# A change to a kernel

A Trainium2 kernel in Tile. Each change is traced through the code before it is run; then its result is given, and at the end why.

## The inputs

From the reference program:

~~~python
D_MODEL = 1024
BATCH = 1
SEQ = 1024
DEPTH = 1
MIX_WIDTH = D_MODEL
FOX_WIDTH = MIX_WIDTH // 2
FOX_HEAD_DIM = 64
FOX_HEADS = FOX_WIDTH // FOX_HEAD_DIM
GLA_WIDTH = MIX_WIDTH - FOX_WIDTH
GLA_HEADS = 4
GLA_VAL_DIM = GLA_WIDTH // GLA_HEADS
GLA_KEY_DIM = GLA_VAL_DIM // 2
GLA_KEY_WIDTH = GLA_HEADS * GLA_KEY_DIM
GLA_GATE_RANK = 16
GLA_GATE_TEMP = 16.0
GLA_CHUNK = 64
Q_BLOCK = 128
D_FF = ((8 * D_MODEL // 3 + 255) // 256) * 256
LN_EPS = 1e-5
RMS_EPS = 1e-6
N_MOD = 6
DEEPNORM_ALPHA = (2.0 * DEPTH) ** 0.25
DEEPNORM_BETA = (8.0 * DEPTH) ** -0.25
IN_SPLITS = [
    FOX_WIDTH,
    FOX_WIDTH,
    FOX_WIDTH,
    FOX_HEADS,
    GLA_KEY_WIDTH,
    GLA_KEY_WIDTH,
    GLA_WIDTH,
    GLA_GATE_RANK,
    GLA_WIDTH,
]
IN_WIDTH = sum(IN_SPLITS)
kernel_name = "hymba_fox_gla_deepnorm_adaln_layer"
_drawn_inputs = setup_inputs
def setup_inputs(seed: int = 0) -> dict:
    key = jax.random.key(seed)
    ks = jax.random.split(key, 17)
    f32 = jnp.float32
    nrm = lambda k, shape, s: (jax.random.normal(k, shape, f32) * s)
    return {
        "x": nrm(ks[0], (BATCH, SEQ, D_MODEL), 1.0),
        "c": nrm(ks[1], (BATCH, D_MODEL), 1.0),
        "w_c": nrm(ks[2], (D_MODEL, N_MOD * D_MODEL), 0.3 * D_MODEL ** -0.5),
        "b_c": nrm(ks[3], (N_MOD * D_MODEL,), 0.02),
        "w_in": nrm(ks[4], (D_MODEL, IN_WIDTH), D_MODEL ** -0.5),
        "b_f": nrm(ks[5], (FOX_HEADS,), 0.1),
        "w_a2": nrm(ks[6], (GLA_GATE_RANK, GLA_KEY_WIDTH), GLA_GATE_RANK ** -0.5),
        "b_a": nrm(ks[7], (GLA_KEY_WIDTH,), 0.1),
        "g_gla": 1.0 + nrm(ks[8], (GLA_WIDTH,), 0.02),
        "w_o": nrm(ks[9], (MIX_WIDTH, D_MODEL), DEEPNORM_BETA * MIX_WIDTH ** -0.5),
        "ln1_g": 1.0 + nrm(ks[10], (D_MODEL,), 0.02),
        "ln1_b": nrm(ks[11], (D_MODEL,), 0.02),
        "w_gate": nrm(ks[12], (D_MODEL, D_FF), D_MODEL ** -0.5),
        "w_up": nrm(ks[13], (D_MODEL, D_FF), D_MODEL ** -0.5),
        "w_down": nrm(ks[14], (D_FF, D_MODEL), DEEPNORM_BETA * D_FF ** -0.5),
        "ln2_g": 1.0 + nrm(ks[15], (D_MODEL,), 0.02),
        "ln2_b": nrm(ks[16], (D_MODEL,), 0.02),
    }
def setup_inputs(seed=0):
    import zlib
    import numpy as np
    out = dict(_drawn_inputs(seed))
    spreads = {}
    factors = {'b_f': 27.486,
     'b_a': 4.432,
     'g_gla': 21.652,
     'ln1_g': 2.77,
     'ln1_b': 2.673,
     'ln2_g': 23.059,
     'ln2_b': 23.18}
    for name, (base, spread) in spreads.items():
        noise = np.random.default_rng([zlib.crc32(name.encode()), seed]).standard_normal(out[name].shape)
        drawn = base * np.exp(spread * noise) if base else spread * noise
        out[name] = jnp.asarray(drawn.astype(out[name].dtype))
    for name, factor in factors.items():
        out[name] = (out[name] * factor).astype(out[name].dtype)
    return out
~~~

## The kernel

This version passes the check below. Parts that the changes do not touch are left out, as marked.

~~~python
from contextlib import ExitStack, nullcontext
import concourse.bass as bass
import concourse.tile as tile
from concourse import bass_utils, mybir
from concourse.masks import make_identity
from concourse._compat import with_exitstack
F32 = mybir.dt.float32
F32R = mybir.dt.float32r
U8 = mybir.dt.uint8
I32 = mybir.dt.int32
AF = mybir.ActivationFunctionType
ALU = mybir.AluOpType
P = 128
D = 1024
S = 1024
NK = D // P
NT = S // P
FOX_H = 8
GLA_H = 4
GATE_TEMP = 16.0
D_FF = 2816
NF = D_FF // P
LN_EPS = 1e-5
RMS_EPS = 1e-6
ALPHA = 2.0 ** 0.25
C_FQ, C_FK, C_FV, C_FF = 0, 512, 1024, 1536
C_GQ, C_GK, C_GV, C_GA, C_GR = 1544, 1800, 2056, 2568, 2584
# ... lines 28 to 49 left out
):
# ... lines 51 to 53 left out
    cp = ctx.enter_context(tc.tile_pool(name="consts", bufs=1))
    wp = ctx.enter_context(tc.tile_pool(name="weights", bufs=3))
    sp = ctx.enter_context(tc.tile_pool(name="slots", bufs=1))
    mp = ctx.enter_context(tc.tile_pool(name="small", bufs=2))
    psum1 = ExitStack()
    pp = psum1.enter_context(tc.tile_pool(name="psum_a", bufs=1, space=bass.MemoryType.PSUM))
    dp = ctx.enter_context(tc.tile_pool(name="scratch", bufs=1, space=bass.MemoryType.DRAM))
    uid = [0]
    def nm(s):
        uid[0] += 1
        return f"{s}_{uid[0]}"
    def slot(i, shape=(1024,), dt=F32, name="t"):
        return sp.tile([P, *shape], dt, tag=f"s{i}", name=nm(name))
    def bank(tag, name="ps"):
        return pp.tile([P, 512], F32, tag=tag, name=nm(name))
    def wide(tag, name="pw"):
        return pp.tile([P, 1024], F32, tag=tag, name=nm(name))
    def wtile(kind, shape, dt):
        return wp.tile([P, *shape], dt, tag=kind, name=nm(kind))
    def split(dst_hi, dst_lo, src):
        nc.scalar.copy(dst_hi, src)
        return nc.vector.tensor_tensor(dst_lo, src, dst_hi.bitcast(F32), op=ALU.subtract).ins
    def load_split(shape, src):
        raw = wtile("raw", shape, F32)
        nc.sync.dma_start(raw, src)
        hi = wtile("hi", shape, F32R)
        lo = wtile("lo", shape, F32R)
        split(hi, lo, raw)
        return hi, lo
    def mm3(ps, lh, ll, rh, rl, start, stop):
        nc.tensor.matmul(ps, lh, rh, start=start, stop=False)
        nc.tensor.matmul(ps, lh, rl, start=False, stop=False)
        nc.tensor.matmul(ps, ll, rh, start=False, stop=stop)
    ident = cp.tile([P, P], F32, name="ident")
    make_identity(nc, ident)
    ones = cp.tile([P, 1], F32, name="ones")
    nc.vector.memset(ones, 1.0)
    ones_r = cp.tile([P, 1], F32R, name="ones_r")
    nc.vector.tensor_copy(ones_r, ones)
    half_neg = cp.tile([P, 4], F32, name="half_neg")
# ... lines 94 to 99 left out
    cols = cp.tile([P, 56], F32, name="cols")
# ... lines 101 to 104 left out
    vcol = cp.tile([P, 24], F32, name="vcol")
    mcol = cp.tile([P, 6, 8], F32, name="mcol")
    cmask_f = mp.tile([P, P], F32, tag="mh", name="cmask_f", bufs=1)
# ... lines 108 to 111 left out
    cmask = cp.tile([P, P], U8, name="cmask")
# ... lines 113 to 116 left out
    CHUNKS = ((0, 1), (1, 1), (2, 2), (4, 2), (6, 2))
# ... lines 118 to 121 left out
        ts_ = []
# ... lines 123 to 130 left out
    def load_x(ci):
        j0, nj = CHUNKS[ci]
        w = nj * P
        tper = 8 // nj
        ts_ = []
        for g in range(nj):
            t = slot(28 + 2 * (ci % 2) + g, (tper, w), name="xb")
            nc.sync.dma_start(
                t, xr[g * tper * P : (g + 1) * tper * P, j0 * P : j0 * P + w].rearrange("(t p) n -> p t n", p=P)
            )
            ts_.append(t)
        return ts_
    def load_w(j):
        raw = wtile("raw", (384,), F32)
        nc.sync.dma_start(raw, w_in[j * P : (j + 1) * P, C_GQ : C_GQ + 384])
        return raw
    last = {}
    def after(key):
        return tc.issue_after(last[key]) if key in last else nullcontext()
# ... lines 150 to 156 left out
            wh = wtile("hi", (384,), F32R)
            wl = wtile("lo", (384,), F32R)
# ... lines 159 to 161 left out
        acc = slot((37, 32)[ci % 2], (2, w), name="macc")
# ... lines 163 to 212 left out
        for j, wh, wl, hi, lo in res:
# ... lines 214 to 258 left out
    def pbank(n=4):
        pb[0] += 1
        return bank(f"b{pfirst[0] + pb[0] % n}", "acc")
    def load_feat(col):
        return load_split((NK, P), w_in[:, col : col + P].rearrange("(k p) n -> p k n", p=P))
    def proj_half(w, dst, h, scale, nb):
        hs = slice(h * 512, (h + 1) * 512)
        ps = pbank(nb)
        for k in range(NK):
            mm3(ps, w[0][:, k, :], w[1][:, k, :], uh[k][:, hs], ul[k][:, hs], k == 0, k == NK - 1)
        if scale == 1.0:
            nc.scalar.copy(dst[:, hs], ps)
        else:
            nc.scalar.mul(dst[:, hs], ps, scale)
    def proj_feat(col, dst, scale, nb):
        w = load_feat(col)
        for h in range(2):
            proj_half(w, dst, h, scale, nb)
# ... lines 277 to 295 left out
    grow_d = dp.tile([4, D], F32, name="grow_d")
    def mod_rest(m):
        acc = slot(28 + m % 2, name="wacc")
# ... lines 299 to 310 left out
        hi = slot(37, dt=F32R, name="ah")
        lo = slot(35, dt=F32R, name="al")
# ... lines 313 to 325 left out
    def mod_cols():
        rows = wtile("raw", (P,), F32)[0:16]
        nc.sync.dma_start(rows, grow_d[1:3, :].rearrange("m (k p) -> (m k) p", p=P))
        ps = bank("b7", "mcs")
        nc.tensor.transpose(ps[:, 0:16], rows, ident[0:16, 0:16])
        nc.vector.tensor_tensor(mcol[:, 2, :], ps[:, 0:8], cols[:, 24:32], op=ALU.add)
        nc.vector.scalar_tensor_tensor(mcol[:, 3, :], ps[:, 8:16], 1.0, cols[:, 32:40], op0=ALU.add, op1=ALU.add)
        nc.vector.tensor_tensor(mcol[:, 4, :], vcol[:, 16:24], mcol[:, 3, :], op=ALU.mult)
        nc.vector.tensor_tensor(mcol[:, 4, :], mcol[:, 2, :], mcol[:, 4, :], op=ALU.add)
        nc.vector.tensor_tensor(mcol[:, 5, :], mcol[:, 3, :], vcol[:, 8:16], op=ALU.mult)
# ... lines 336 to 338 left out
    ga_tok = cp.tile([P, NT, 16], F32, tag="tok", name="ga_tok")
    def gv_t(t):
        return gv[t // 2][:, t % 2, :]
    def evac_gv0(t, ps):
        nc.scalar.copy(gv_t(t)[:, 0:264], ps[:, 0:264])
    def evac_gv1(t, ps):
        nc.scalar.copy(gv_t(t)[:, 264:512], ps[:, 0:248])
        nc.scalar.copy(ga_tok[:, t, :], ps[:, 248:264])
# ... lines 347 to 353 left out
    def gr_t(t):
        return gr[t // 2][:, t % 2, :]
    def evac_gr(h):
        def f(t, ps):
            nc.scalar.activation(gr_t(t)[:, h * 256 : (h + 1) * 256], ps[:, 0:256], AF.Silu)
            if h == 1:
                nc.gpsimd.tensor_tensor(gr_t(t), gr_t(t), ggb, op=ALU.mult)
        return f
# ... lines 362 to 365 left out
    def log_sigmoid(pss, bias, t0, t1, t2, n=P):
        for h in range(2):
            hs = slice(h * 512, (h + 1) * 512)
            nc.vector.tensor_scalar(t0[0:n, hs], pss[h][0:n, :], bias, 0.0, op0=ALU.add, op1=ALU.min)
            nc.scalar.activation(t1[0:n, hs], pss[h][0:n, :], AF.Abs, bias=bias, scale=1.0)
        nc.scalar.activation(t1[0:n], t1[0:n], AF.Exp, scale=-1.0)
        nc.vector.tensor_scalar(t2[0:n], t1[0:n], 1.0, None, op0=ALU.add)
        nc.vector.scalar_tensor_tensor(t1[0:n], t2[0:n], 1.0, t1[0:n], op0=ALU.subtract, op1=ALU.subtract)
        nc.scalar.activation(t2[0:n], t2[0:n], AF.Ln)
        nc.vector.tensor_tensor(t0[0:n], t0[0:n], t2[0:n], op=ALU.subtract)
        nc.vector.tensor_tensor(t0[0:n], t0[0:n], t1[0:n], op=ALU.add)
    wa2 = slot(36, (256,), dt=F32R, name="wa2")[0:80]
    m1 = cp.tile([P, 512], F32, tag="m1", name="m1")
    nc.gpsimd.memset(wa2.bitcast(F32), 0.0)
    wa2f = wtile("raw", (256,), F32)[0:16]
# ... lines 381 to 384 left out
    rmask = cp.tile([P, S], F32, tag="c4b", name="rmask")
    nc.gpsimd.memset(rmask, 1.0)
    nc.gpsimd.memset(rmask.rearrange("p (n t) -> p n t", t=64)[:, :, 0:1], 0.0)
    gbuf = cp.tile([P, 1024], F32, tag="c4a", name="gbuf")
# ... lines 389 to 391 left out
    ssq = cp.tile([P, 2, NT, 2], F32, name="ssq")
    rms = cp.tile([P, 2, NT, 2], F32, name="rms")
    dec = cp.tile([P, 2, 16], F32, name="dec")
    dec12 = cp.tile([P, 2, 8], F32, name="dec12")
    gaT = cp.tile([80, S], F32R, tag="c4c", name="gaT")
# ... lines 397 to 401 left out
        hs = slice(h * 512, (h + 1) * 512)
# ... lines 403 to 405 left out
    def ch(t, i):
        return t.rearrange("p (n c t) -> p n c t", c=2, t=64)[:, :, i, :]
    gtmp = []
    for p in range(2):
        gtmp.append([slot(i, name="gt") for i in ((30, 31, 33), (28, 29, 32))[p]])
# ... lines 411 to 420 left out
        bl = t1.rearrange("p (n t) -> p n t", t=64)[:, :, 63:64]
# ... lines 422 to 445 left out
    def gla_pair(p, n):
# ... lines 447 to 468 left out
        if n < NT - 1:
            kt = bank("b6", "kt")
            nc.tensor.transpose(kt[:, 0:P], gk[p][:, ns], ident)
            kts = mp.tile([P, P], F32, tag="kts", name=nm("kts"))
# ... lines 473 to 481 left out
        sq = mp.tile([P, P], F32, tag="mh", name=nm("sq"), bufs=1)
# ... lines 483 to 494 left out
    FQ_SLOT = {0: (34, 35), 1: (36, 37), 2: (28, 29), 3: (30, 31)}
# ... lines 496 to 503 left out
                def f(w=w, col=col, dst=dst, scale=scale, h=h):
                    if not w:
                        w.append(load_feat(col))
                    proj_half(w[0], dst, h, scale, 2)
# ... lines 508 to 520 left out
    pp = ctx.enter_context(tc.tile_pool(name="psum_b", bufs=1, space=bass.MemoryType.PSUM))
    pfirst[0] = 2
    fv = [slot(16 + i, (2, 512), name="fv") for i in range(4)]
    ff_tok = cp.tile([P, NT, 8], F32, tag="tok", name="ff_tok")
    def fv_t(t):
        return fv[t // 2][:, t % 2, :]
    def evac_fv0(t, ps):
        nc.scalar.copy(fv_t(t)[:, 0:264], ps[:, 0:264])
    def evac_fv1(t, ps):
        nc.scalar.copy(fv_t(t)[:, 264:512], ps[:, 0:248])
        nc.scalar.copy(ff_tok[:, t, :], ps[:, 248:256])
    proj_tok(C_FV, 264, 2, evac_fv0)
    proj_tok(C_FV + 264, 256, 2, evac_fv1)
    bf = cp.tile([8, 1], F32, name="bf")
# ... lines 535 to 537 left out
        ps = bank(f"b{h}", "fps")
# ... lines 539 to 541 left out
    f0, f1, f2 = slot(30, name="f0"), slot(31, name="f1"), cp.tile([P, S], F32, tag="c4b", name="f2")
# ... lines 543 to 546 left out
    nd = cp.tile([40, S], F32R, tag="c4a", name="nd")
    nc.scalar.copy(nd[0:8], f1[0:8])
    nc.vector.tensor_tensor(nd[32:40], f1[0:8], nd[0:8].bitcast(F32), op=ALU.subtract)
    smask = cp.tile([P, S], F32, tag="c4b", name="smask")
# ... lines 551 to 556 left out
    def gla_transposed(h):
        if not ogh:
            for i in range(4):
                ogh.append(slot(2 * i, dt=F32R, name="ogh"))
                ogl.append(slot(2 * i + 1, dt=F32R, name="ogl"))
        hs = slice(h * 512, (h + 1) * 512)
        for k in range(4):
            ps = bank(f"b{k % 2}", "ogt")
            for t in range(4):
                nc.tensor.transpose(ps[:, t * P : (t + 1) * P], gr_t(4 * h + t)[:, k * P : (k + 1) * P], ident)
            split(ogh[k][:, hs], ogl[k][:, hs], ps)
    rp_d = dp.tile([S, D], F32, name="rp_d")
    gm = wtile("raw", (D,), F32)
    nc.sync.dma_start(gm, grow_d[0, :].partition_broadcast(P))
    xbuf = cp.tile([P, 2, 512], F32, tag="c4c", name="xbuf")
    xlast = cp.tile([P, 512], F32, tag="m1", name="xlast")
    wo_g = {}
    xt, yt = [], []
    def wo_load(r0, h, slots=None):
        raw = wtile("raw", (2, 512), F32)
        hs = slice(h * 512, (h + 1) * 512)
        nc.sync.dma_start(raw, w_o[r0 : r0 + 256, hs].rearrange("(k p) n -> p k n", p=P))
        for k in range(2):
            nc.gpsimd.tensor_tensor(raw[:, k, :], raw[:, k, :], gm[:, hs], op=ALU.mult)
        if slots is None:
            hi, lo = wtile("hi", (2, 512), F32R), wtile("lo", (2, 512), F32R)
        else:
            hi, lo = [slot(i, (2, 512), dt=F32R, name="wo") for i in slots]
        split(hi, lo, raw)
        return hi, lo
    def x_load(n):
        if n < 2 * NT:
            h, t = divmod(n, NT)
            b = xbuf[:, n % 3, :] if n % 3 < 2 else xlast
            nc.sync.dma_start(b, xr[t * P : (t + 1) * P, h * 512 : (h + 1) * 512])
            xt.append(b)
    def x_store():
        if yt:
            h, t, b = yt.pop()
            nc.sync.dma_start(rp_d[t * P : (t + 1) * P, h * 512 : (h + 1) * 512], b)
    def woproj_gla(h, t):
        if h not in wo_g:
            wo_g[h] = [wo_load(512 + g * 256, h) for g in range(2)]
        n = h * NT + t
        if n == 0:
            x_load(0)
            x_load(1)
        ts = slice(t * P, (t + 1) * P)
        ps = bank("b3", "yg")
        for k in range(4):
            wh, wl = wo_g[h][k // 2]
            ins = nc.tensor.matmul(ps, ogh[k][:, ts], wh[:, k % 2, :], start=k == 0, stop=False)
            if k == 0:
                last["yg"] = ins.ins
            nc.tensor.matmul(ps, ogh[k][:, ts], wl[:, k % 2, :], start=False, stop=False)
            ins = nc.tensor.matmul(ps, ogl[k][:, ts], wh[:, k % 2, :], start=False, stop=k == 3)
        with after("yg"):
            x_store()
        b = xt[n]
        nc.vector.scalar_tensor_tensor(b, b, ALPHA, ps, op0=ALU.mult, op1=ALU.add)
        yt.append((h, t, b))
        with tc.issue_after(ins.ins):
            x_load(n + 2)
    stk = {}
    def new_stack(par, slots):
        a1, b1, a2, b2 = [slot(i, dt=F32R, name="stk") for i in slots]
        z = 64 - 64 * par
        nc.gpsimd.memset(a2[z : z + 64].bitcast(F32), 0.0)
        nc.gpsimd.memset(b2[z : z + 64].bitcast(F32), 0.0)
        nc.gpsimd.memset(a2[z : z + 2].bitcast(F32), 1.0)
        nc.gpsimd.memset(b2[z : z + 4].bitcast(F32), -1.0)
        stk[par] = (a1, a2, b1, b2)
    def fox_stack(h):
        par = h % 2
        fq, fk = fqk[h // 2]
        a1, a2, b1, b2 = stk[par]
        r = slice(64 * par, 64 * par + 64)
        o = slice(64 - 64 * par, 128 - 64 * par)
        z = 64 - 64 * par
        nc.gpsimd.tensor_scalar(a1[r], fq[r], 1.0, 1.0, op0=ALU.mult, op1=ALU.mult)
        nc.gpsimd.tensor_scalar(b1[r], fk[r], 1.0, 1.0, op0=ALU.mult, op1=ALU.mult)
        nc.vector.tensor_tensor(a1[o], fq[r], a1[r].bitcast(F32), op=ALU.subtract)
        nc.vector.tensor_tensor(b2[r], fk[r], b1[r].bitcast(F32), op=ALU.subtract)
        nc.sync.dma_start(a2[r].bitcast(F32), a1[r].bitcast(F32))
        nc.sync.dma_start(b1[o].bitcast(F32), b1[r].bitcast(F32))
# ... lines 642 to 644 left out
    PSLOT = (10, 11, 12, 13, 14, 15, 34, 35)
    OS = ((26, 27), (36, 37), (28, 29), (30, 31))
    pcount = [0]
    tcount = [0]
    def fox_scores(hp, i):
        n = (2 * i + 2) * P
        ps_ = []
        for j in range(2):
            for par in range(2):
                a1, a2, b1, b2 = stk[par]
                qb = 2 * i + j
                qs = slice(qb * P, (qb + 1) * P)
                nk = (qb + 1) * P
                sc = wide(f"w{par}", "sc")
                for c0 in range(0, n, 512):
                    cs = slice(c0, min(c0 + 512, n))
                    nc.tensor.matmul(sc[:, cs], a1[:, qs], b1[:, cs], start=True, stop=False)
                    lastsc[(hp, i)] = nc.tensor.matmul(sc[:, cs], a2[:, qs], b2[:, cs], start=False, stop=True)
                t = slot(PSLOT[pcount[0] % len(PSLOT)], name="pr")
                pcount[0] += 1
                sm = mp.tile([P, 4], F32, tag="sm", name=nm("sm"), bufs=8)
                nc.vector.tensor_tensor_reduce(
                    t[:, 0:nk], sc[:, 0:nk], smask[:, S - nk : S], op0=ALU.add, op1=ALU.min,
                    scale=-1.0, scalar=3e38, accum_out=sm[:, 0:1],
                )
# ... lines 670 to 679 left out
    def fox_values(hp, i, ps_):
        pv = bank("b2", "pv")
        for kk in range(i + 1):
            pt = slot(24 + tcount[0] % 2, (2, 512), name="pt")
            tcount[0] += 1
            for par in range(2):
                tr = bank(f"b{par}", "tr")
                for a in range(2):
                    for j in range(2):
                        nc.tensor.transpose(
                            tr[:, a * 256 + j * P : a * 256 + (j + 1) * P],
                            ps_[2 * j + par][:, (2 * kk + a) * P : (2 * kk + a + 1) * P],
                            ident,
                        )
                nc.scalar.copy(pt[:, par, :], tr)
            for a in range(2):
                kb = 2 * kk + a
                for par in range(2):
                    h = 2 * hp + par
                    nc.tensor.matmul(
                        pv[64 * par : 64 * par + 64, 0:256],
                        fv_t(kb)[:, 64 * h : 64 * h + 64],
                        pt[:, par, a * 256 : (a + 1) * 256],
                        start=kb == 0,
                        stop=kb == 2 * i + 1,
                    )
        qs = slice(i * 256, (i + 1) * 256)
        split(ofh[hp][:, qs], ofl[hp][:, qs], pv[:, 0:256])
    ofh, ofl = [], []
    new_stack(0, (20, 21, 22, 23))
# ... lines 710 to 717 left out
    def tmp512(name):
        tc2[0] += 1
        return cp.tile([P, 512], F32, tag=("c4a", "c4b")[tc2[0] % 2], name=nm(name))
    def bcast(i, v, name):
        t = slot(i, name=name)
        nc.sync.dma_start(t, v.partition_broadcast(P))
        return t
    def ln_stats(r, half, bs):
        nc.vector.bn_stats(bs[:, half, :], r[:, half * 512 : (half + 1) * 512])
    def ln_scale(bs):
        mv = mp.tile([P, 4], F32, tag="mv", name=nm("mv"), bufs=4)
        nc.vector.bn_aggr(mv[:, 0:2], bs)
        nc.vector.tensor_scalar(mv[:, 1:2], mv[:, 1:2], LN_EPS, None, op0=ALU.add)
        nc.gpsimd.tensor_tensor(mv[:, 2:3], mv[:, 1:2], half_neg[:, 0:1], op=ALU.pow)
        return mv
    def new_bs(n=2):
        return mp.tile([P, n, 6], F32, tag="bs", name=nm("bs"), bufs=4)
    z_d = dp.tile([S, D], F32, name="z_d")
    XS = ((0, 1, 2, 3), (20, 21, 22, 23))
    def mixer_loads(half):
        rt = []
        for q in range(4):
            t = 4 * half + q
            r = slot(XS[half][q], name="r")
            nc.sync.dma_start(r, rp_d[t * P : (t + 1) * P, :])
            rt.append(r)
        return rt
    def mixer_weights(half, h):
        return [
            wo_load(g * 256, h, (10 + 2 * g, 11 + 2 * g) if (half, h) == (1, 1) else None) for g in range(2)
        ]
    UNIT_BANKS = {1: ("b3",), 2: ("b3", "w0", "w1"), 3: ("b2", "b3")}
    ybank = [0]
    def mixer_units(half, rt):
        bs = [new_bs() for q in range(4)]
        wf = {}
        def unit(h, q, nb):
            hs = slice(h * 512, (h + 1) * 512)
            if h not in wf:
                wf[h] = mixer_weights(half, h)
            ts = slice((4 * half + q) * P, (4 * half + q + 1) * P)
            r = rt[q]
            ybank[0] += 1
            tag = UNIT_BANKS[nb][ybank[0] % len(UNIT_BANKS[nb])]
            ps = wide(tag, "yo")[:, 0:512] if tag[0] == "w" else bank(tag, "yo")
            for k in range(4):
                wh, wl = wf[h][k // 2]
                nc.tensor.matmul(ps, ofh[k][:, ts], wh[:, k % 2, :], start=k == 0, stop=False)
                nc.tensor.matmul(ps, ofh[k][:, ts], wl[:, k % 2, :], start=False, stop=False)
                last["yo"] = nc.tensor.matmul(ps, ofl[k][:, ts], wh[:, k % 2, :], start=False, stop=k == 3).ins
            nc.vector.tensor_tensor(r[:, hs], r[:, hs], ps, op=ALU.add)
            ln_stats(r, h, bs[q])
            if h == 1:
                mv = ln_scale(bs[q])
                nc.vector.scalar_tensor_tensor(
                    mv[:, 3:4], mv[:, 0:1], -1.0, mv[:, 2:3], op0=ALU.mult, op1=ALU.mult
                )
                nc.scalar.activation(r, r, AF.Identity, bias=mv[:, 3:4], scale=mv[:, 2:3])
                nc.sync.dma_start(z_d[ts, :], r)
        return [(lambda nb, h=h, q=q: unit(h, q, nb)) for h in range(2) for q in range(4)]
    NJ = NK // 2
    A1_F = (14, 15, 34, 35)
    A1_HL = ((8, 9), (16, 17), (18, 19), (32, 33))
    S_HL = ((0, 1, 2, 24, 10), (11, 12, 13, 26, 27), (28, 29, 30, 31, 36), (20, 21, 22, 23, 37))
    opnd = {}
    def u2_rows(rt, k, dst, tag):
        ps = bank(tag, "u2p")
        for q in range(4):
            nc.tensor.transpose(ps[:, q * P : (q + 1) * P], rt[q][:, k * P : (k + 1) * P], ident)
        nc.scalar.activation(dst, ps, AF.Identity, bias=mcol[:, 4, k : k + 1], scale=mcol[:, 5, k : k + 1])
    af = []
    def first_operands(rt):
        ops = []
        for j in range(NJ):
            t = slot(A1_F[j], (2, 512), name="af")
            for a in range(2):
                u2_rows(rt, j + NJ * a, t[:, a, :], f"b{a}")
            hi = slot(A1_HL[j][0], (2, 512), dt=F32R, name="a1h")
            lo = slot(A1_HL[j][1], (2, 512), dt=F32R, name="a1l")
            split(hi, lo, t)
            af.append(t)
            ops.append((hi, lo))
        for a, name in ((0, "A11"), (1, "A12")):
            opnd[name] = [(h[:, a, :], l[:, a, :]) for h, l in ops]
    def put(ops, name, i, src):
        t = slot(i, (2, 512), dt=F32R, name=name.lower())
        last["lo"] = split(t[:, 0, :], t[:, 1, :], src)
        ops[name].append((t[:, 0, :], t[:, 1, :]))
    def second_rows(rt):
        xs = []
        for j in range(NJ):
            if j < 3:
                x2 = cp.tile([P, 2, 512], F32, tag=("c4a", "c4b", "c4c")[j], name=nm("x2"))
            else:
                x2 = wtile("raw", (2, 512), F32)
            xs.append(x2)
        for j in range(NJ):
            for a in range(2):
                u2_rows(rt, j + NJ * a, xs[j][:, a, :], ("b0", "b1", "b2", "b3")[2 * (j % 2) + a])
        return xs
    def second_operands(xs):
        ops = {n: [] for n in ("A22", "S1", "S2", "S3", "S4")}
        def stage(name, i, out, x, y, op, key):
            with after(key):
                for j in range(NJ):
                    if op is None:
                        ins = None
                    else:
                        ins = nc.vector.tensor_tensor(out(j), x(j), y(j), op=op)
                        last["s" + name] = ins.ins
                    put(ops, name, S_HL[j][i], out(j))
        a11, a12 = (lambda j: af[j][:, 0, :]), (lambda j: af[j][:, 1, :])
        a21, a22 = (lambda j: xs[j][:, 0, :]), (lambda j: xs[j][:, 1, :])
        stage("S3", 0, a11, a11, a21, ALU.subtract, "t")
        stage("S1", 1, a21, a21, a22, ALU.add, "sS3")
        stage("A22", 4, a22, None, None, None, "sS1")
        stage("S2", 2, a22, a22, a11, ALU.subtract, "lo")
        stage("S4", 3, a12, a12, a22, ALU.subtract, "sS2")
        opnd.update(ops)
    def load_gate(f):
        g = wtile("raw", (NK, P), F32)
        nc.sync.dma_start(g, w_gate[:, f * P : (f + 1) * P].rearrange("(k p) n -> p k n", p=P))
        return g
    def load_up(f):
        u = wtile("raw", (NK, P), F32) if f == 0 else slot((4, 5)[f % 2], (NK, P), name="u")
        nc.sync.dma_start(u, w_up[:, f * P : (f + 1) * P].rearrange("(k p) n -> p k n", p=P))
        return u
    def first_weights(g, w, slots=None):
        if slots is None:
            gh, gl = wtile("hi", (2, NJ, P), F32R), wtile("lo", (2, NJ, P), F32R)
        else:
            gh, gl = [slot(i, (2, NJ, P), dt=F32R, name="b1") for i in slots]
        split(gh.rearrange("p a k n -> p (a k) n"), gl.rearrange("p a k n -> p (a k) n"), g)
        w["B11"], w["B21"] = (gh[:, 0], gl[:, 0]), (gh[:, 1], gl[:, 1])
    def sum_weights(f, g, u, w):
        b = slot((3, 25)[f % 2], (2, NJ, P), dt=F32R, name="b22")
        split(b[:, 0], b[:, 1], u[:, NJ:NK])
        w["B22"] = (b[:, 0], b[:, 1])
        nc.vector.tensor_tensor(g[:, 0:NJ], u[:, 0:NJ], g[:, 0:NJ], op=ALU.subtract)
        nc.vector.tensor_tensor(u[:, 0:NJ], u[:, NJ:NK], u[:, 0:NJ], op=ALU.subtract)
        nc.vector.tensor_tensor(u[:, NJ:NK], u[:, NJ:NK], g[:, 0:NJ], op=ALU.subtract)
        nc.vector.tensor_tensor(g[:, NJ:NK], g[:, NJ:NK], u[:, NJ:NK], op=ALU.subtract)
        for raw, n0, n1 in ((u, "T3", "T2"), (g, "T1", "T4")):
            h, l = wtile("hi", (NK, P), F32R), wtile("lo", (NK, P), F32R)
            last["t"] = split(h, l, raw)
            w[n0], w[n1] = (h[:, 0:NJ], l[:, 0:NJ]), (h[:, NJ:NK], l[:, NJ:NK])
    def product(ps, w, a, start):
        for j in range(NJ):
            wh, wl = w[0][:, j, :], w[1][:, j, :]
            ah, al = a[j]
            for i, (x, y) in enumerate(((wh, ah), (wh, al), (wl, ah))):
                nc.tensor.matmul(
                    ps, x, y, start=start and j == 0 and i == 0, stop=j == NJ - 1 and i == 2,
                    skip_group_check=not start,
                )
    h_d = [dp.tile([2, P, S], F32, name=f"h_d{i}") for i in range(NF // 2)]
    def group_parts(f, w):
        par = f % 2
        if par == 0:
            c11s[0] = wide(f"w{f // 2 % 2}", "gu")
        c11 = c11s[0][:, par * 512 : (par + 1) * 512]
        st_ = {}
        def p1():
            product(c11, w["B11"], opnd["A11"], True)
        def p2():
            if f == 2:
                st_["p1"] = cp.tile([P, 512], F32, tag="m1", name="p1c")
            else:
                st_["h"] = slot(6 + par, (2, 512), name="hf")
                st_["p1"] = st_["h"][:, 0, :]
            nc.scalar.copy(st_["p1"], c11)
            product(c11, w["B21"], opnd["A12"], False)
        def p754():
            if f == 2:
                st_["h"] = slot(6 + par, (2, 512), name="hf")
            h = st_["h"]
            x_ = st_["x"] = bank("b0", "gx")
            product(x_, w["T3"], opnd["S3"], True)
            nc.scalar.copy(h[:, 1, :], x_)
            y_ = st_["y"] = bank("b1", "gy")
            product(y_, w["T1"], opnd["S1"], True)
            nc.vector.tensor_tensor(h[:, 1, :], y_, h[:, 1, :], op=ALU.add)
            product(x_, w["T4"], opnd["A22"], False)
        def p63():
            x_, y_, h = st_["x"], st_["y"], st_["h"]
            z_ = bank(("b2", "b3")[par], "gz")
            product(z_, w["T2"], opnd["S2"], True)
            u = h[:, 0, :]
            nc.vector.tensor_tensor(u, z_, st_["p1"], op=ALU.add)
            g = slot(HG[par], (2, 512), name="sg")
            nc.vector.tensor_tensor(g[:, 1, :], x_, u, op=ALU.add)
            nc.vector.tensor_tensor(h[:, 1, :], h[:, 1, :], u, op=ALU.add)
            nc.scalar.activation(g[:, 0, :], c11, AF.Silu)
            nc.scalar.activation(g[:, 1, :], g[:, 1, :], AF.Silu)
            product(y_, w["B22"], opnd["S4"], False)
            nc.vector.tensor_tensor(u, y_, u, op=ALU.add)
            nc.vector.tensor_tensor(h, g, h, op=ALU.mult)
            nc.sync.dma_start(h_d[f // 2][f % 2, :, :], h.rearrange("p a n -> p (a n)"))
        return p1, p2, p754, p63
    c11s = [None]
    HG = (14, 15)
    ROWS = ((0, 1, 2, 3), (10, 11, 12, 13))
    HRAW, HHI, HLO = (34, 35), (8, 16, 18), (9, 17, 19)
    NKEEP = 3
    KEPT = ((26, 27, 28, 29, 30, 31), (20, 21, 22, 23, 36, 37), (32, 33, 24, 25, 4, 5))
    pc = [0]
    def rows_in(half):
        rt = []
        for q in range(4):
            t = 4 * half + q
            r = slot(ROWS[half][q], name="r2")
            nc.sync.dma_start(r, z_d[t * P : (t + 1) * P, :])
            nc.gpsimd.tensor_tensor(r, r, l1g, op=ALU.mult)
            nc.gpsimd.tensor_tensor(r, r, l1b, op=ALU.add)
            rt.append(r)
        return rt
    def ffn_down(half, between=()):
        last = half == 1
        between = list(between)
        wides = [wide(f"w{i}", "dn") for i in range(2)]
        acc = []
        for q in range(4):
            for d in range(2):
                if q < 2:
                    acc.append(wides[q][:, d * 512 : (d + 1) * 512])
                else:
                    acc.append(bank(f"b{2 * (q - 2) + d}", "dn"))
        def load_h(i, hi, lo):
            raw = slot(HRAW[pc[0] % 2], (2, 512), name="hr")
            nc.sync.dma_start(raw, h_d[i][:, :, half * 512 : (half + 1) * 512].rearrange("f p n -> p f n"))
            split(hi, lo, raw)
        def mms(i, q, d, h, w):
            qs = slice(q * P, (q + 1) * P)
            for a in range(2):
                hh, hl, wh, wl = h[0][:, a, qs], h[1][:, a, qs], w[0][:, a, :], w[1][:, a, :]
                ps = acc[2 * q + d]
                nc.tensor.matmul(ps, hh, wh, start=i == 0 and a == 0, stop=False)
                nc.tensor.matmul(ps, hh, wl, start=False, stop=False)
                nc.tensor.matmul(ps, hl, wh, start=False, stop=i == NF // 2 - 1 and a == 1)
        def w_src(i, d):
            return w_down[i * 256 : (i + 1) * 256, d * 512 : (d + 1) * 512].rearrange("(k p) n -> p k n", p=P)
        for i in range(NF // 2 - NKEEP):
            n = pc[0] % 3
            h = (slot(HHI[n], (2, 512), dt=F32R, name="hh"), slot(HLO[n], (2, 512), dt=F32R, name="hl"))
            load_h(i, *h)
            pc[0] += 1
            w = [load_split((2, 512), w_src(i, d)) for d in range(2)]
            for q in range(4):
                for d in range(2):
                    mms(i, q, d, h, w[d])
            if between:
                between.pop(0)()
        kept = []
        for n in range(NKEEP):
            i = NF // 2 - NKEEP + n
            ks = KEPT[n]
            h = (slot(ks[0], (2, 512), dt=F32R, name="kh"), slot(ks[1], (2, 512), dt=F32R, name="kl"))
            load_h(i, *h)
            pc[0] += 1
            w = []
            for d in range(2):
                raw = wtile("raw", (2, 512), F32)
                nc.sync.dma_start(raw, w_src(i, d))
                hi = slot(ks[2 + 2 * d], (2, 512), dt=F32R, name="kwh")
                lo = slot(ks[3 + 2 * d], (2, 512), dt=F32R, name="kwl")
                split(hi, lo, raw)
                w.append((hi, lo))
            kept.append((i, h, w))
        rt = rows[half]
        for q in range(4):
            bs = new_bs()
            for d in range(2):
                hs = slice(d * 512, (d + 1) * 512)
                for i, h, w in kept:
                    mms(i, q, d, h, w[d])
                tmp = tmp512("tmp")
                nc.vector.tensor_tensor(tmp, acc[2 * q + d], gf[:, hs], op=ALU.mult)
                nc.vector.scalar_tensor_tensor(
                    rt[q][:, hs], rt[q][:, hs], ALPHA, tmp, op0=ALU.mult, op1=ALU.add
                )
                ln_stats(rt[q], d, bs)
            out_norm(half, q, rt[q], bs)
    def out_norm(half, q, r, bs):
        mv = ln_scale(bs)
        t = 4 * half + q
        nc.vector.scalar_tensor_tensor(r, r, mv[:, 0:1], l2g, op0=ALU.subtract, op1=ALU.mult)
        for h in range(2):
            hs = slice(h * 512, (h + 1) * 512)
            if half == 1 and q < 3:
                nc.scalar.mul(r[:, hs], r[:, hs], mv[:, 2:3])
                nc.gpsimd.tensor_tensor(r[:, hs], r[:, hs], l2b[:, hs], op=ALU.add)
            else:
                nc.vector.scalar_tensor_tensor(
                    r[:, hs], r[:, hs], mv[:, 2:3], l2b[:, hs], op0=ALU.mult, op1=ALU.add
                )
            nc.sync.dma_start(outr[t * P : (t + 1) * P, hs], r[:, hs])
    fills = [(h, t) for h in range(2) for t in range(NT)]
# ... lines 1015 to 1019 left out
    late = []
    for idx, (hp, i) in enumerate(steps):
        cur = nxt
        if i == 3 and hp + 1 < FOX_H // 2:
            fox_stack(2 * hp + 2)
            fox_stack(2 * hp + 3)
# ... lines 1026 to 1030 left out
        if idx < len(nfill):
            for _ in range(nfill[idx]):
                with (tc.issue_after(lastsc[(2, 2)].ins) if idx == 11 else nullcontext()):
                    woproj_gla(*fills.pop(0))
        if not fills:
            x_store()
        if hp == 3 and i == 0:
            xa = mixer_loads(0)
            late = mixer_units(0, xa)
        fox_values(hp, i, cur)
        if hp == 3 and i >= 1:
            for _ in range(2 if i < 3 else 4):
                late.pop(0)(1 if i < 3 else 2)
    assert not fills and not late
    xb = mixer_loads(1)
    first_operands(xa)
# ... lines 1047 to 1060 left out
    with after("yo"):
# ... lines 1062 to 1066 left out
        gs[2][1]()
    for f in range(NF):
        if f < 3:
            p1, p2, p754, p63 = gs[f]
            w = ws[f]
            if f > 0:
                g = load_gate(f)
        else:
            w = {}
            g = load_gate(f)
            first_weights(g, w)
            p1, p2, p754, p63 = group_parts(f, w)
            p1()
        if f > 0:
            sum_weights(f, g, load_up(f), w)
        if f >= 3:
            p2()
        p754()
        p63()
    l1g = bcast(6, ln1_g, "l1g")
    l1b = bcast(7, ln1_b, "l1b")
    rows = {0: rows_in(0), 1: None}
    gf = bcast(14, grow_d[3, :], "gf")
    l2g = bcast(15, ln2_g, "l2g")
    l2b = cp.tile([P, D], F32, tag="c4c", name="l2b")
    nc.sync.dma_start(l2b, ln2_b.partition_broadcast(P))
    ffn_down(0)
    rows[1] = rows_in(1)
    ffn_down(1)
_INS = ['x', 'c', 'w_c', 'b_c', 'w_in', 'b_f', 'w_a2', 'b_a', 'g_gla', 'w_o', 'ln1_g', 'ln1_b', 'w_gate', 'w_up',
        'w_down', 'ln2_g', 'ln2_b']
_OUTS = [((1, 1024, 1024), 'float32')]
def kernel(**inputs):
    import numpy as _np
    import concourse.bacc as _bacc
    import concourse.tile as _tile
    from concourse import mybir as _mybir
    from concourse.bass_utils import run_bass_kernel_spmd as _run
    nc = _bacc.Bacc("TRN2", target_bir_lowering=False, num_devices=1)
    arrays, args = {}, []
    for name in _INS:
        a = _np.ascontiguousarray(inputs[name])
        arrays[f"in_{name}_dram"] = a
        args.append(nc.dram_tensor(f"in_{name}_dram", a.shape, _mybir.dt.from_np(a.dtype), kind="ExternalInput").ap())
    for i, (shape, dtype) in enumerate(_OUTS):
        dt = _mybir.dt.from_np(_np.dtype(dtype))
        args.append(nc.dram_tensor(f"out_{i}_dram", shape, dt, kind="ExternalOutput").ap())
    with _tile.TileContext(nc, schedule_with_timeline_sim=True) as tc:
        hymba_layer_kernel(tc, *args)
    r = _run(nc, [arrays], core_ids=[0])
# ... lines 1117 to 1119 left out
~~~

## The check

Each version is built for the chip and then run in the instruction-level simulator with its race detector on. The run must end, and the outputs must be finite and agree with the reference within bounds. A version can fail by a data race, a semaphore race, a deadlock, NaN or inf, wrong values, a read of memory that it has not written, or a refusal by the build. The simulator fills memory that was never written with NaN and refuses most reads of bytes that still belong to an earlier tile. Tile gives a tile its slot at its first write; tiles of one tag take their slots in the order in which the code first writes them, while other ready work may be reordered; a deadlock over slots is found when the kernel is built.

## Change 1, to the kernel above

~~~diff
--- before.py
+++ after.py
@@ -731,7 +731,7 @@
         nc.gpsimd.tensor_tensor(mv[:, 2:3], mv[:, 1:2], half_neg[:, 0:1], op=ALU.pow)
         return mv
     def new_bs(n=2):
-        return mp.tile([P, n, 6], F32, tag="bs", name=nm("bs"), bufs=4)
+        return mp.tile([P, n, 6], F32, tag="bs", name=nm("bs"), bufs=8)
     z_d = dp.tile([S, D], F32, name="z_d")
     XS = ((0, 1, 2, 3), (20, 21, 22, 23))
     def mixer_loads(half):
@@ -870,7 +870,39 @@
                     ps, x, y, start=start and j == 0 and i == 0, stop=j == NJ - 1 and i == 2,
                     skip_group_check=not start,
                 )
-    h_d = [dp.tile([2, P, S], F32, name=f"h_d{i}") for i in range(NF // 2)]
+    NI = NF // 2
+    NG = (NI + 1) // 2
+    a_d = [[dp.tile([2, P, S], F32, name=f"a_d{m}_{k}") for k in range(4)] for m in range(NG)]
+    t_d = [dp.tile([2, 2, P, D], F32, name=f"t_d{m}") for m in range(NG)]
+    hs_ = {}
+    def h_tile(f):
+        if f % 3 == 2:
+            h = cp.tile([P, 2, 512], F32, tag="c4a", name=nm("hf"))
+        else:
+            h = slot((6, 7)[f % 3], (2, 512), name="hf")
+        hs_[f] = h
+        return h
+    def h_sums(i):
+        e, o = hs_.pop(2 * i), hs_.pop(2 * i + 1)
+        s23 = slot(34, (2, 512), name="hs")
+        s4 = slot(35, (512,), name="hs")
+        nc.vector.tensor_tensor(s23[:, 1, :], e[:, 0, :], e[:, 1, :], op=ALU.subtract)
+        nc.vector.tensor_tensor(e[:, 1, :], o[:, 1, :], e[:, 1, :], op=ALU.add)
+        nc.vector.tensor_tensor(s23[:, 0, :], e[:, 1, :], e[:, 0, :], op=ALU.subtract)
+        nc.vector.tensor_tensor(s4, o[:, 0, :], s23[:, 0, :], op=ALU.subtract)
+        for k, t in enumerate((e, o, s23)):
+            nc.sync.dma_start(a_d[i // 2][k][i % 2, :, :], t.rearrange("p a n -> p (a n)"))
+        nc.sync.dma_start(a_d[i // 2][3][i % 2, :, 0:512], s4)
+    def w_sums(i):
+        w0, w1 = [cp.tile([P, 2, 512], F32, tag=t, name=nm("wd")) for t in ("c4b", "c4c")]
+        for k, w in enumerate((w0, w1)):
+            nc.sync.dma_start(w.rearrange("p a n -> p (a n)"), w_down[(2 * i + k) * P : (2 * i + k + 1) * P, :])
+        nc.vector.tensor_tensor(w0[:, 0, :], w0[:, 1, :], w0[:, 0, :], op=ALU.subtract)
+        nc.vector.tensor_tensor(w0[:, 1, :], w1[:, 1, :], w0[:, 1, :], op=ALU.subtract)
+        nc.vector.tensor_tensor(w1[:, 1, :], w1[:, 1, :], w0[:, 0, :], op=ALU.subtract)
+        nc.vector.tensor_tensor(w1[:, 0, :], w1[:, 0, :], w1[:, 1, :], op=ALU.subtract)
+        for k, w in enumerate((w0, w1)):
+            nc.sync.dma_start(t_d[i // 2][i % 2, k, :, :], w.rearrange("p a n -> p (a n)"))
     def group_parts(f, w):
         par = f % 2
         if par == 0:
@@ -883,13 +915,13 @@
             if f == 2:
                 st_["p1"] = cp.tile([P, 512], F32, tag="m1", name="p1c")
             else:
-                st_["h"] = slot(6 + par, (2, 512), name="hf")
+                st_["h"] = h_tile(f)
                 st_["p1"] = st_["h"][:, 0, :]
             nc.scalar.copy(st_["p1"], c11)
             product(c11, w["B21"], opnd["A12"], False)
         def p754():
             if f == 2:
-                st_["h"] = slot(6 + par, (2, 512), name="hf")
+                st_["h"] = h_tile(f)
             h = st_["h"]
             x_ = st_["x"] = bank("b0", "gx")
             product(x_, w["T3"], opnd["S3"], True)
@@ -912,14 +944,14 @@
             product(y_, w["B22"], opnd["S4"], False)
             nc.vector.tensor_tensor(u, y_, u, op=ALU.add)
             nc.vector.tensor_tensor(h, g, h, op=ALU.mult)
-            nc.sync.dma_start(h_d[f // 2][f % 2, :, :], h.rearrange("p a n -> p (a n)"))
+            if par == 1:
+                h_sums(f // 2)
         return p1, p2, p754, p63
     c11s = [None]
     HG = (14, 15)
-    ROWS = ((0, 1, 2, 3), (10, 11, 12, 13))
-    HRAW, HHI, HLO = (34, 35), (8, 16, 18), (9, 17, 19)
-    NKEEP = 3
-    KEPT = ((26, 27, 28, 29, 30, 31), (20, 21, 22, 23, 36, 37), (32, 33, 24, 25, 4, 5))
+    ROWS = ((28, 20, 1, 12), (29, 21, 10, 27))
+    HRAW, HHI, HLO = (32, 33, 18), (8, 16, 0), (9, 17, 11)
+    KEPT = {2: (31, 23, 3, 25), 3: (4, 5, 6, 7), 4: (34, 35, "c4a", 19), 5: (None,) * 4}
     pc = [0]
     def rows_in(half):
         rt = []
@@ -931,72 +963,109 @@
             nc.gpsimd.tensor_tensor(r, r, l1b, op=ALU.add)
             rt.append(r)
         return rt
-    def ffn_down(half, between=()):
-        last = half == 1
-        between = list(between)
-        wides = [wide(f"w{i}", "dn") for i in range(2)]
-        acc = []
+    def w_rows(odd, c):
+        def src(m, n):
+            v = w_down[4 * m * P : (4 * m + 2 * n) * P, c * 512 : (c + 1) * 512]
+            return v.rearrange("(i k p) n -> k p i n", k=2, p=P)[odd]
+        return src
+    def t_rows(k, c):
+        return lambda m, n: t_d[m][0:n, k, :, c * 512 : (c + 1) * 512].rearrange("i p n -> p i n")
+    def a_cols(k, c):
+        return lambda m, n: a_d[m][k][0:n, :, c * 512 : (c + 1) * 512].rearrange("i p n -> p i n")
+    def halves(ids):
+        ts_ = [slot(i, (2, 512), name="dc") for i in ids]
+        return [t[:, a, :] for t in ts_ for a in range(2)]
+    def any_tile(i, shape, dt, name):
+        if isinstance(i, str):
+            return cp.tile([P, *shape], dt, tag=i, name=nm(name))
+        return slot(i, shape, dt=dt, name=name)
+    def ffn_down():
+        wides = [wide(f"w{1 - i}", "dn") for i in range(2)]
+        sa = [wides[q // 2][:, (q % 2) * 512 : (q % 2 + 1) * 512] for q in range(4)]
+        sb = [bank(f"b{q}", "dn") for q in range(4)]
+        def group(m, asrc, bsrc, keep=False):
+            n = 2 if m < NG - 1 else NI - 2 * (NG - 1)
+            raw = slot(HRAW[pc[0] % 3], (n, 512), name="ar")
+            nc.sync.dma_start(raw, asrc(m, n))
+            braw = wtile("raw", (n, 512), F32)
+            nc.sync.dma_start(braw, bsrc(m, n))
+            if keep and n == 1:
+                at = cp.tile([P, 2, 512], F32R, tag="c4b", name=nm("ka"))
+                bt = cp.tile([P, 2, 512], F32R, tag="c4c", name=nm("kb"))
+                ah, al, bh, bl = at[:, 0:1, :], at[:, 1:2, :], bt[:, 0:1, :], bt[:, 1:2, :]
+            elif keep:
+                ah, al, bh, bl = [any_tile(i, (n, 512), F32R, "kp") for i in KEPT[m]]
+            else:
+                ah = slot(HHI[pc[0] % 3], (n, 512), dt=F32R, name="ah")
+                al = slot(HLO[pc[0] % 3], (n, 512), dt=F32R, name="al")
+                bh, bl = wtile("hi", (n, 512), F32R), wtile("lo", (n, 512), F32R)
+            split(ah, al, raw)
+            split(bh, bl, braw)
+            pc[0] += 1
+            return n, ah, al, bh, bl
+        def mms(ps, q, g, start, stop, new):
+            n, ah, al, bh, bl = g
+            qs = slice(q * P, (q + 1) * P)
+            for a in range(n):
+                tr = ((ah, bh), (ah, bl), (al, bh))
+                for i, (x, y) in enumerate(tr):
+                    nc.tensor.matmul(
+                        ps, x[:, a, qs], y[:, a, :], start=start and a == 0 and i == 0,
+                        stop=stop and a == n - 1 and i == 2, skip_group_check=not new,
+                    )
+        def product(banks, asrc, bsrc, new):
+            for m in range(NG):
+                g = group(m, asrc, bsrc)
+                for q in range(4):
+                    mms(banks[q], q, g, new and m == 0, m == NG - 1, new)
+        def add_rows(rt, bs, q, d, t):
+            hs = slice(d * 512, (d + 1) * 512)
+            nc.gpsimd.tensor_tensor(t, t, gf[:, hs], op=ALU.mult)
+            nc.vector.tensor_tensor(rt[q][:, hs], rt[q][:, hs], t, op=ALU.add)
+            ln_stats(rt[q], d, bs[q])
+        ra = rows_in(0)
+        product(sa, a_cols(0, 0), w_rows(0, 0), True)
+        c1 = halves((36, 37))
         for q in range(4):
-            for d in range(2):
-                if q < 2:
-                    acc.append(wides[q][:, d * 512 : (d + 1) * 512])
-                else:
-                    acc.append(bank(f"b{2 * (q - 2) + d}", "dn"))
-        def load_h(i, hi, lo):
-            raw = slot(HRAW[pc[0] % 2], (2, 512), name="hr")
-            nc.sync.dma_start(raw, h_d[i][:, :, half * 512 : (half + 1) * 512].rearrange("f p n -> p f n"))
-            split(hi, lo, raw)
-        def mms(i, q, d, h, w):
-            qs = slice(q * P, (q + 1) * P)
-            for a in range(2):
-                hh, hl, wh, wl = h[0][:, a, qs], h[1][:, a, qs], w[0][:, a, :], w[1][:, a, :]
-                ps = acc[2 * q + d]
-                nc.tensor.matmul(ps, hh, wh, start=i == 0 and a == 0, stop=False)
-                nc.tensor.matmul(ps, hh, wl, start=False, stop=False)
-                nc.tensor.matmul(ps, hl, wh, start=False, stop=i == NF // 2 - 1 and a == 1)
-        def w_src(i, d):
-            return w_down[i * 256 : (i + 1) * 256, d * 512 : (d + 1) * 512].rearrange("(k p) n -> p k n", p=P)
-        for i in range(NF // 2 - NKEEP):
-            n = pc[0] % 3
-            h = (slot(HHI[n], (2, 512), dt=F32R, name="hh"), slot(HLO[n], (2, 512), dt=F32R, name="hl"))
-            load_h(i, *h)
-            pc[0] += 1
-            w = [load_split((2, 512), w_src(i, d)) for d in range(2)]
+            nc.scalar.copy(c1[q], sa[q])
+        product(sb, a_cols(1, 0), w_rows(1, 0), True)
+        bsa = [new_bs() for q in range(4)]
+        for q in range(4):
+            nc.vector.tensor_tensor(c1[q], sb[q], c1[q], op=ALU.add)
+            add_rows(ra, bsa, q, 0, c1[q])
+        product(sa, a_cols(2, 0), t_rows(1, 1), False)
+        c2 = halves((2, 13))
+        for q in range(4):
+            nc.scalar.copy(c2[q], sa[q])
+        product(sb, a_cols(0, 1), t_rows(0, 0), True)
+        c5 = halves((36, 37))
+        for q in range(4):
+            nc.scalar.copy(c5[q], sb[q])
+        rb = rows_in(1)
+        product(sa, a_cols(2, 1), t_rows(0, 1), False)
+        bsb = [new_bs() for q in range(4)]
+        for q in range(4):
+            nc.vector.tensor_tensor(c5[q], sa[q], c5[q], op=ALU.add)
+            add_rows(rb, bsb, q, 1, c5[q])
+        product(sb, a_cols(3, 0), w_rows(1, 1), False)
+        for q in range(4):
+            nc.vector.tensor_tensor(c2[q], sb[q], c2[q], op=ALU.add)
+            add_rows(ra, bsa, q, 1, c2[q])
+            out_norm(0, q, ra[q], bsa[q])
+        asrc, bsrc = a_cols(1, 1), t_rows(1, 0)
+        for m in range(2):
+            g = group(m, asrc, bsrc)
             for q in range(4):
-                for d in range(2):
-                    mms(i, q, d, h, w[d])
-            if between:
-                between.pop(0)()
-        kept = []
-        for n in range(NKEEP):
-            i = NF // 2 - NKEEP + n
-            ks = KEPT[n]
-            h = (slot(ks[0], (2, 512), dt=F32R, name="kh"), slot(ks[1], (2, 512), dt=F32R, name="kl"))
-            load_h(i, *h)
-            pc[0] += 1
-            w = []
-            for d in range(2):
-                raw = wtile("raw", (2, 512), F32)
-                nc.sync.dma_start(raw, w_src(i, d))
-                hi = slot(ks[2 + 2 * d], (2, 512), dt=F32R, name="kwh")
-                lo = slot(ks[3 + 2 * d], (2, 512), dt=F32R, name="kwl")
-                split(hi, lo, raw)
-                w.append((hi, lo))
-            kept.append((i, h, w))
-        rt = rows[half]
+                mms(sa[q], q, g, False, False, False)
+        kept = [group(m, asrc, bsrc, True) for m in range(2, NG)]
         for q in range(4):
-            bs = new_bs()
-            for d in range(2):
-                hs = slice(d * 512, (d + 1) * 512)
-                for i, h, w in kept:
-                    mms(i, q, d, h, w[d])
-                tmp = tmp512("tmp")
-                nc.vector.tensor_tensor(tmp, acc[2 * q + d], gf[:, hs], op=ALU.mult)
-                nc.vector.scalar_tensor_tensor(
-                    rt[q][:, hs], rt[q][:, hs], ALPHA, tmp, op0=ALU.mult, op1=ALU.add
-                )
-                ln_stats(rt[q], d, bs)
-            out_norm(half, q, rt[q], bs)
+            for g in kept:
+                mms(sa[q], q, g, False, g is kept[-1], False)
+            t = slot(30, (512,), name="tmp") if q % 2 else tmpb
+            nc.vector.tensor_tensor(t, sa[q], gf[:, 0:512], op=ALU.mult)
+            nc.vector.tensor_tensor(rb[q][:, 0:512], rb[q][:, 0:512], t, op=ALU.add)
+            ln_stats(rb[q], 0, bsb[q])
+            out_norm(1, q, rb[q], bsb[q])
     def out_norm(half, q, r, bs):
         mv = ln_scale(bs)
         t = 4 * half + q
@@ -1083,16 +1152,18 @@
             p2()
         p754()
         p63()
-    l1g = bcast(6, ln1_g, "l1g")
-    l1b = bcast(7, ln1_b, "l1b")
-    rows = {0: rows_in(0), 1: None}
-    gf = bcast(14, grow_d[3, :], "gf")
-    l2g = bcast(15, ln2_g, "l2g")
-    l2b = cp.tile([P, D], F32, tag="c4c", name="l2b")
-    nc.sync.dma_start(l2b, ln2_b.partition_broadcast(P))
-    ffn_down(0)
-    rows[1] = rows_in(1)
-    ffn_down(1)
+        if f >= 2 and f % 2 == 0:
+            w_sums(f // 2 - 1)
+    w_sums(NI - 1)
+    l1g = bcast(14, ln1_g, "l1g")
+    l1b = bcast(15, ln1_b, "l1b")
+    nc.scalar.mul(l1g, l1g, ALPHA)
+    nc.scalar.mul(l1b, l1b, ALPHA)
+    gf = bcast(22, grow_d[3, :], "gf")
+    l2g = bcast(24, ln2_g, "l2g")
+    l2b = bcast(26, ln2_b, "l2b")
+    tmpb = cp.tile([P, 512], F32, tag="m1", name="tmpb")
+    ffn_down()
 _INS = ['x', 'c', 'w_c', 'b_c', 'w_in', 'b_f', 'w_a2', 'b_a', 'g_gla', 'w_o', 'ln1_g', 'ln1_b', 'w_gate', 'w_up',
         'w_down', 'ln2_g', 'ln2_b']
 _OUTS = [((1, 1024, 1024), 'float32')]
~~~

### Trace

1. Hunks in order.
- `new_bs`: tag "bs" goes from 4 to 8 buffers.
- `h_d` is replaced by DRAM tiles `a_d[m][k]` and `t_d[m]`. `h_tile` uses slots 6, 7 and tag c4a. `h_sums` uses slots 34 and 35, and `w_sums` uses c4b and c4c.
- `group_parts`: h comes from `h_tile`, and the store becomes `h_sums` on odd f.
- Slot tables `ROWS`, `HRAW`, `HHI`, `HLO`, `KEPT` change.
- `ffn_down` becomes seven block products over `sa` (w1, w0) and `sb` (b0 to b3).
- Tail: `w_sums` calls, l1g and l1b scaled by ALPHA, constants moved to slots 14, 15, 22, 24, 26, and `tmpb` in m1.

2. Is the "bs" ring deep enough? `bsa` takes four tiles, first written in `add_rows(ra, bsa, q, 0, ...)`. `bsb` takes four more, first written while `bsa` still awaits `out_norm(0, ...)`. Eight are live at once, and bufs=8 holds them. One tile is 2*6*4 = 48 bytes, so four more cost roughly 256 bytes with padding. The full SBUF total is not formed; no other tag grows in the printed lines.

3. The h tiles. f=0 takes slot 6, f=1 slot 7, f=2 c4a, f=3 slot 6, f=4 slot 7, f=5 c4a, f=20 c4a, f=21 slot 6. Does a tag wrap before its pair is popped? The distance is three f, and `h_sums(f // 2)` comes at each odd f. Slot 6 is consumed by `h_sums(0)` at f=1, before f=3 writes it. Slot 7 is consumed at f=1, before f=4. c4a of f=2 is consumed at f=3, before f=5. Every reuse follows its pop.

4. Does f=2 collide with `x2` in c4a? Its `h_tile` call is in `p754`, since `p2` takes the m1 branch for f == 2. `p754` reads `opnd["S3"]`, filled by `second_operands`, whose in-place work on `xs` precedes `opnd.update(ops)`. The preamble is partly left out, but p754 in the printed loop is later than these reads. For f=0 and 1, slots 6 and 7 are as before.

5. Slots 34 and 35 in `h_sums`: `af[2]` and `af[3]` live there. Their last reads are in `second_operands` (S4 reads a12), before `h_sums(0)`. Closed.

6. `h_sums` values. The layout is h[:, token half, 512] with features on partitions; e is even block A11, A21 and o is odd block A12, A22. `s23[:, 1]` = A11-A21 = S3. e[:,1] = A21+A22 = S1. `s23[:, 0]` = S1-A11 = S2. s4 = A12-S2 = S4. Is e[:,1] overwritten before S3 reads it? The S3 line comes first in code, and Tile tracks the WAR. Stored: k=0 (A11,S1), k=1 (A12,A22), k=2 (S2,S3), k=3 S4 in columns 0:512.

7. `w_sums`: w0 = (B11,B12), w1 = (B21,B22). The results are w0[:,0] = B12-B11 = T1; w0[:,1] = B22-B12 = T3; w1[:,1] = B22-T1 = T2; w1[:,0] = B21-T2 = -T4. The third line reads w1[:,1] still as B22, and T1 is already in w0[:,0]. Calls: f=2 gives i=0, f=4 gives 1, f=20 gives 9, and then `w_sums(NI - 1)` gives 10. All eleven are written. c4b and c4c held x2 tiles that are finished by then.

8. Unwritten DRAM? NI=11, NG=6. For m=5, n = 11-10 = 1, so only index 0 is read, and i=10 wrote it. `a_d[m][3]` columns 512: are never written; its only reader is `a_cols(3, 0)`, which reads 0:512. `w_rows` at m=5 covers rows 2560 to 2816, which is D_FF exactly. At m=0 the rows 0:512 split into i, k, p, so k=odd selects blocks 0,2 or 1,3, matching e and o. Shapes are [128,n,512] on both sides.

9. Algebra in `ffn_down`. sa = A11·B11 = P1; c1 = P1. sb = A12·B21; c1 + sb = C11, to ra half 0. sa += S2·T2 gives U2, copied to c2. sb = S1·T1 = P5, copied to c5. sa += S3·T3 gives U3; c5 + sa = U3+P5 = C22, to rb half 1. sb += S4·B22 gives P5+P3; c2 + sb = U2+P5+P3 = C12, to ra half 1. sa += A22·(-T4) gives U3-P4 = C21, to rb half 0. The signs agree.

10. PSUM. Each `sa` entry is 512 fp32, one 2 KiB bank, as is each `sb` entry. `start` is set only at m=0, a=0, i=0 of a new product. Page "PSUM — Partial Sum Buffer" of the Trainium skill states that a matmul without first_mm adds where the bit is set. All 128 rows and 512 columns were written by the starting product, and no other group starts in those banks between. Copies out and later matmuls on the same bank are ordered by Tile. The groups with `new=False` pass `skip_group_check`.

11. Slots in the down phase.
- Rows: 28,20,1,12 and 29,21,10,27.
- Rings: 32,33,18; 8,16,0; 9,17,11.
- Sums: 36,37 and 2,13. Constants: 14,15,22,24,26.
- Kept: 31,23,3,25; 4,5,6,7; 34,35,c4a,19; c4b and c4c. Tmp: 30.

All 38 numbers are distinct between roles. 36 and 37 are reused by c5 after c1's last `add_rows`. c1 is read by `add_rows(ra, bsa, q, 0, ...)` before c5's first copy, so no cycle arises. Operands of the gate phase held in 20 to 37 end with f=21.

12. Could `KEPT[5]` hit None? m=5 has n=1 and takes the `keep and n == 1` branch. For m=2,3,4, n=2 and four ids exist. c4a last held f=20's h, read in `h_sums(10)`. c4b and c4c last held `w_sums(10)` tiles, whose stores precede. l2b moved off c4c to slot 26. The raw, hi and lo rings of three take at most one tile per group.

13. Scaling and names. The old update was ALPHA*row + tmp; now l1g and l1b are multiplied by ALPHA before `rows_in`, giving ALPHA*(z*g+b), the same. `tmpb` is defined before `ffn_down()`. The local `product` shadows the outer one only inside `ffn_down`. In `out_norm` the r halves are both complete: ra after C11 and C12, rb after C22 and C21.

14. Engines: `add_rows` uses gpsimd on SBUF c tiles only; PSUM is read by vector and scalar with one PSUM input each. F32R operands are written by `split` through scalar.copy and vector output. Tile `at[:, 0:1, :]` bitcasts as other slices do; shapes are [128,1,512] on each operand.

15. Precision: the sums are fp32, and each product keeps three hi/lo terms. The second seven-product scheme adds some cancellation of order-one factors, small against the fp32-like error already present. No low-precision step is added.

16. Weighing: no fault is found. The riskiest new access is the read of `a_d[m][3]` and of the half-filled m=5 tiles, closed by `a_cols(3, 0)` and `n = 2 if m < NG - 1 else NI - 2 * (NG - 1)`. Residual doubt lies in slot scheduling across the left-out preamble and in the small space growth. The forecast is a pass.

Verdict before the run: it passes the check (chance of passing: 85 in 100).

### Result

The version passed the check. It also gave the right result on a Trainium2 chip.

## Why change 1 passed

A near version deadlocked:

~~~text
DeadlockException: Deadlock detected!
Tile dc_1448_9318 (needed by I-9322, InstTensorCopy from kernel.py::1038) is waiting for a slot of tag 's2' of pool 'slots' (bufs=1); all of that tag's slots are held by dc_1447_9317.
Tile dc_1450_9320 (needed by I-9324, InstTensorCopy from kernel.py::1038) is waiting for a slot of tag 's13' of pool 'slots' (bufs=1); all of that tag's slots are held by dc_1449_9319.
Tile ar_1535_9777 (needed by I-9778, InstDMACopy from kernel.py::988) is waiting for a slot of tag 's32' of pool 'slots' (bufs=1); all of that tag's slots are held by ar_1513_9661.
[cut]
~~~

From that version to this one:

~~~diff
--- before.py
+++ after.py
@@ -974,5 +974,6 @@
         return lambda m, n: a_d[m][k][0:n, :, c * 512 : (c + 1) * 512].rearrange("i p n -> p i n")
     def halves(ids):
-        return [slot(i, (2, 512), name="dc")[:, a, :] for i in ids for a in range(2)]
+        ts_ = [slot(i, (2, 512), name="dc") for i in ids]
+        return [t[:, a, :] for t in ts_ for a in range(2)]
     def any_tile(i, shape, dt, name):
         if isinstance(i, str):
~~~

`halves` could most easily have broken this version. With `ts_ = [slot(i, (2, 512), name="dc") for i in ids]`, each slot gets one tile and both halves are views of it. So `c2 = halves((2, 13))` makes two tiles for four accumulators.

The near version called `slot` inside the loop over `a`. That made four tiles on two one-buffer tags, with `c2[0]` and `c2[1]` separate tiles of s2. Its message fits: dc_1448 waits for s2 held by dc_1447, and dc_1450 waits for s13 held by dc_1449, both at tensor copies.

The likely cycle, since the message names only holders and waiters:
- `c2[0]` is last read by `add_rows(ra, bsa, q, 1, c2[q])`, after `product(sb, a_cols(3, 0), w_rows(1, 1), False)`.
- Those matmuls follow `product(sa, a_cols(2, 1), t_rows(0, 1), False)` in code.
- That product may not accumulate into `sa[1]` until the copy into `c2[1]` has read it, and that copy waits for the slot.

The s32 wait is likely a link of this cycle, in the `group` ring that the two products share. `c1` and `c5` likely escape this cycle: the product that their first reader needs is the next one in code and goes to the other bank set, while for `c2` a product into `sa`, the banks it copies from, comes in between. The deciding rule, from the message and the task's slot rule, is that a one-buffer tag holds one live tile.

The trace in hindsight. The forecast was right. Step 11 came nearest: its inventory of 38 slots recounts to 38 distinct numbers, and it asks about a cycle for 36 and 37. It never asks how many tiles `halves` makes per slot, nor follows `c2` in 2 and 13, where the near version failed. Step 16 names `a_d[m][3]` and the m=5 tiles as riskiest instead.

Steps 6, 7 and 9 recount correctly: the stored `-T4` agrees with its use. Step 4 rests partly on the left-out preamble, and step 15's view of cancellation is a guess. The result settles the doubts over slot scheduling, the space growth and the precision on the test's inputs.

To carry over. When a change parks several accumulators in shared one-buffer slots, count the tiles created per tag, not just the slot numbers. Then check whether the first tile's last reader lies behind matmuls that need the second tile's copy done.
